# A change to a kernel

A Trainium2 kernel in Tile. Each change is traced through the code before it is run; then its result is given, and at the end why.

## The reference

~~~python
import jax
import jax.numpy as jnp
from jax import lax
import numpy as np
D_MODEL = 1024
BATCH = 1
SEQ = 1024
DEPTH = 1
GRID_W = 64
CTX_LEN = 256
N_HEADS = 8
HEAD_DIM = 64
ATTN_W = N_HEADS * HEAD_DIM
WIN_ROWS_MAX = 8
WIN_COLS = 16
FOURIER_GROUPS = 4
FOURIER_GROUP_DIM = 64
FOURIER_W = FOURIER_GROUPS * FOURIER_GROUP_DIM
CONV_W = 256
CONV_K = 31
N_BRANCHES = 3
NORM_EPS = 1e-6
IN_SIZES = (ATTN_W,) * 4 + (FOURIER_W,) * 2 + (CONV_W,) * 3 + (D_MODEL,) * N_BRANCHES
IN_W = sum(IN_SIZES)
kernel_name = 'hybrid_natten_fourier_conformer_prefix_block'
def rms_norm(x, g):
    xf = x.astype(jnp.float32)
    y = xf * lax.rsqrt(jnp.mean(xf * xf, axis=-1, keepdims=True) + NORM_EPS)
    return (y * g.astype(jnp.float32)).astype(x.dtype)
def layer_norm(x, g, b):
    xf = x.astype(jnp.float32)
    xc = xf - jnp.mean(xf, axis=-1, keepdims=True)
    var = jnp.mean(xc * xc, axis=-1, keepdims=True)
    y = xc * lax.rsqrt(var + NORM_EPS) * g.astype(jnp.float32) + b.astype(jnp.float32)
    return y.astype(x.dtype)
def split_in(p):
    return jnp.split(p, np.cumsum(IN_SIZES)[:-1].tolist(), axis=-1)
def heads(t):
    return t.reshape(t.shape[0], t.shape[1], N_HEADS, HEAD_DIM)
def context_attention(q, k, v):
    s = jnp.einsum('bqhd,bkhd->bhqk', q, k, preferred_element_type=jnp.float32) * (HEAD_DIM ** -0.5)
    p = jax.nn.softmax(s, axis=-1).astype(v.dtype)
    return jnp.einsum('bhqk,bkhd->bqhd', p, v)
def neighbourhood_attention(q, k, v, k_ctx, v_ctx, rpb):
    B, S, H, Dh = q.shape
    rows = S // GRID_W
    kr = min(WIN_ROWS_MAX, rows)
    nw = kr * WIN_COLS
    scale = Dh ** -0.5
    cols = jnp.arange(GRID_W)
    col_start = jnp.clip(cols - WIN_COLS // 2, 0, GRID_W - WIN_COLS)
    key_cols = col_start[:, None] + jnp.arange(WIN_COLS)
    dc_idx = key_cols - cols[:, None] + (WIN_COLS - 1)
    q_rows = jnp.moveaxis(q.reshape(B, rows, GRID_W, H, Dh), 1, 0)
    def one_row(args):
        r, q_r = args
        row_start = jnp.clip(r - kr // 2, 0, rows - kr)
        key_rows = row_start + jnp.arange(kr)
        tok = (key_rows[None, :, None] * GRID_W + key_cols[:, None, :]).reshape(-1)
        k_w = jnp.take(k, tok, axis=1).reshape(B, GRID_W, nw, H, Dh)
        v_w = jnp.take(v, tok, axis=1).reshape(B, GRID_W, nw, H, Dh)
        dr_idx = key_rows - r + (WIN_ROWS_MAX - 1)
        bias = rpb[:, dr_idx[None, :, None], dc_idx[:, None, :]].reshape(H, GRID_W, nw)
        s_win = jnp.einsum('bqhd,bqkhd->bhqk', q_r, k_w, preferred_element_type=jnp.float32) * scale + bias
        s_ctx = jnp.einsum('bqhd,blhd->bhql', q_r, k_ctx, preferred_element_type=jnp.float32) * scale
        p = jax.nn.softmax(jnp.concatenate([s_win, s_ctx], axis=-1), axis=-1).astype(v.dtype)
        return (jnp.einsum('bhqk,bqkhd->bqhd', p[..., :nw], v_w)
                + jnp.einsum('bhql,blhd->bqhd', p[..., nw:], v_ctx))
    out = lax.map(one_row, (jnp.arange(rows), q_rows))
    return jnp.moveaxis(out, 0, 1).reshape(B, S, H, Dh)
def fourier_mix(u):
    B, N, _ = u.shape
    ug = u.astype(jnp.float32).reshape(B, N, FOURIER_GROUPS, FOURIER_GROUP_DIM)
    f = jnp.fft.fftn(ug, axes=(1, 3), norm='ortho').real
    return f.reshape(B, N, FOURIER_W).astype(u.dtype)
def conv_module(c_a, c_b, w_dw, b_dw, ln_g, ln_b, w_pw):
    u = c_a * jax.nn.sigmoid(c_b)
    u = lax.conv_general_dilated(u, w_dw[:, None, :], window_strides=(1,),
                                 padding=[(CONV_K // 2, CONV_K // 2)],
                                 dimension_numbers=('NWC', 'WIO', 'NWC'),
                                 feature_group_count=CONV_W) + b_dw
    u = jax.nn.silu(layer_norm(u, ln_g, ln_b))
    return u @ w_pw
def branch_tail(attn_o, g_a, u_f, g_f, c_a, c_b, g_c, s_a, s_f, s_c,
                w_four, conv_dw, conv_db, ln_g, ln_b, w_pw, p_attn, p_four, p_conv, w_out):
    B, N = attn_o.shape[:2]
    y_a = (attn_o.reshape(B, N, ATTN_W) * jax.nn.silu(g_a)) @ p_attn
    y_f = ((fourier_mix(u_f) @ w_four) * jax.nn.silu(g_f)) @ p_four
    y_c = (conv_module(c_a, c_b, conv_dw, conv_db, ln_g, ln_b, w_pw) * jax.nn.silu(g_c)) @ p_conv
    merged = jax.nn.sigmoid(s_a) * y_a + jax.nn.sigmoid(s_f) * y_f + jax.nn.sigmoid(s_c) * y_c
    return merged @ w_out
def setup_inputs(seed: int = 0) -> dict:
    key = jax.random.key(seed)
    ks = jax.random.split(key, 20)
    def nrm(k, shape, s):
        return jax.random.normal(k, shape, jnp.float32) * s
    return {
        'x': nrm(ks[0], (BATCH, SEQ, D_MODEL), 1.0),
        'c': nrm(ks[1], (BATCH, D_MODEL), 1.0),
        'ctx': nrm(ks[2], (BATCH, CTX_LEN, D_MODEL), 1.0),
        'c_ctx': nrm(ks[3], (D_MODEL,), 1.0),
        'w_mod': nrm(ks[4], (DEPTH, D_MODEL, 3 * D_MODEL), 0.5 * D_MODEL ** -0.5),
        'b_mod': nrm(ks[5], (DEPTH, 3 * D_MODEL), 0.01),
        'g_pre': 1.0 + nrm(ks[6], (DEPTH, D_MODEL), 0.02),
        'g_post': 1.0 + nrm(ks[7], (DEPTH, D_MODEL), 0.02),
        'w_in': nrm(ks[8], (DEPTH, D_MODEL, IN_W), D_MODEL ** -0.5),
        'rpb': nrm(ks[9], (DEPTH, N_HEADS, 2 * WIN_ROWS_MAX - 1, 2 * WIN_COLS - 1), 0.5),
        'w_four': nrm(ks[10], (DEPTH, FOURIER_W, FOURIER_W), FOURIER_W ** -0.5),
        'conv_dw': nrm(ks[11], (DEPTH, CONV_K, CONV_W), CONV_K ** -0.5),
        'conv_db': nrm(ks[12], (DEPTH, CONV_W), 0.01),
        'conv_ln_g': 1.0 + nrm(ks[13], (DEPTH, CONV_W), 0.02),
        'conv_ln_b': nrm(ks[14], (DEPTH, CONV_W), 0.01),
        'w_pw': nrm(ks[15], (DEPTH, CONV_W, CONV_W), CONV_W ** -0.5),
        'p_attn': nrm(ks[16], (DEPTH, ATTN_W, D_MODEL), ATTN_W ** -0.5),
        'p_four': nrm(ks[17], (DEPTH, FOURIER_W, D_MODEL), FOURIER_W ** -0.5),
        'p_conv': nrm(ks[18], (DEPTH, CONV_W, D_MODEL), CONV_W ** -0.5),
        'w_out': nrm(ks[19], (DEPTH, D_MODEL, D_MODEL), D_MODEL ** -0.5),
    }
def reference(x, c, ctx, c_ctx, w_mod, b_mod, g_pre, g_post, w_in, rpb, w_four,
              conv_dw, conv_db, conv_ln_g, conv_ln_b, w_pw, p_attn, p_four, p_conv, w_out):
    sc = jax.nn.silu(c)
    sc_ctx = jax.nn.silu(c_ctx)
    for l in range(DEPTH):
        tail_w = (w_four[l], conv_dw[l], conv_db[l], conv_ln_g[l], conv_ln_b[l], w_pw[l],
                  p_attn[l], p_four[l], p_conv[l], w_out[l])
        shift, scale, gate = jnp.split(sc @ w_mod[l] + b_mod[l], 3, axis=-1)
        shift_c, scale_c, gate_c = jnp.split(sc_ctx @ w_mod[l] + b_mod[l], 3, axis=-1)
        h = rms_norm(x, g_pre[l]) * (1.0 + scale[:, None, :]) + shift[:, None, :]
        hc = rms_norm(ctx, g_pre[l]) * (1.0 + scale_c) + shift_c
        update_ctx = l < DEPTH - 1
        if update_ctx:
            qc, kc, vc, *rest_c = split_in(hc @ w_in[l])
        else:
            kc, vc = jnp.split(hc @ w_in[l][:, ATTN_W:3 * ATTN_W], 2, axis=-1)
        kc, vc = heads(kc), heads(vc)
        q, k, v, *rest = split_in(h @ w_in[l])
        attn = neighbourhood_attention(heads(q), heads(k), heads(v), kc, vc, rpb[l])
        y = branch_tail(attn, *rest, *tail_w)
        x = x + gate[:, None, :] * rms_norm(y, g_post[l])
        if update_ctx:
            attn_c = context_attention(heads(qc), kc, vc)
            yc = branch_tail(attn_c, *rest_c, *tail_w)
            ctx = ctx + gate_c * rms_norm(yc, g_post[l])
    return x
_drawn_inputs = setup_inputs
def setup_inputs(seed=0):
    import zlib
    import numpy as np
    out = dict(_drawn_inputs(seed))
    spreads = {}
    factors = {'b_mod': 5.172,
     'g_pre': 6.523,
     'g_post': 25.982,
     'rpb': 5.323,
     'conv_db': 50.985,
     'conv_ln_g': 39.654,
     'conv_ln_b': 64.0}
    for name, (base, spread) in spreads.items():
        noise = np.random.default_rng([zlib.crc32(name.encode()), seed]).standard_normal(out[name].shape)
        drawn = base * np.exp(spread * noise) if base else spread * noise
        out[name] = jnp.asarray(drawn.astype(out[name].dtype))
    for name, factor in factors.items():
        out[name] = (out[name] * factor).astype(out[name].dtype)
    return out
~~~

## The kernel

This version passes the check below. Parts that the changes do not touch are left out, as marked.

~~~python
import math
from contextlib import ExitStack
import numpy as np
import concourse.bass as bass
import concourse.tile as tile
from concourse import mybir
from concourse._compat import with_exitstack
from concourse.masks import make_identity
F32 = mybir.dt.float32
F32R = mybir.dt.float32r
BF16 = mybir.dt.bfloat16
AF = mybir.ActivationFunctionType
ALU = mybir.AluOpType
PSUM = bass.MemoryType.PSUM
DRAM = bass.MemoryType.DRAM
P = 128
D = 1024
T = 1024
TC = 256
KT = D // P
EPS = 1e-6
NEG = -1.0e30
GW = 64
ROWS = T // GW
# ... lines 25 to 29 left out
Q0, K0, V0, GA0, UF0, GF0, CA0, CB0, GC0, SA0, SF0, SC0 = (
# ... lines 31 to 36 left out
def f32(ap):
    return ap.bitcast(F32)
@with_exitstack
def block_kernel(ctx: ExitStack, tc: tile.TileContext, x, ctxt, cvec, cctx, wmodt, wgate,
                 rows2, cols, w_in, rpbp, w_four, w_pw, pst, w_out, masks, bdc, bds, dcos, dsin, out):
    nc = tc.nc
    pe, act, dve, pool, sp = nc.tensor, nc.scalar, nc.vector, nc.gpsimd, nc.sync
    def after(later, earlier):
        tc.add_manual_dep(later.ins, earlier.ins.name,
                          mybir.DependencyInfo(mybir.DependencyClass.NoSync, mybir.DependencyReason.DATA),
                          reason="issue order")
    def pools(stack, **kw):
# ... lines 49 to 55 stand in the diff
    wp = ctx.enter_context(tc.tile_pool(name="wp", bufs=2))
    hstack = ctx.enter_context(ExitStack())
    hp = pools(hstack, name="hp", bufs=1)
    colt = cst.tile([P, NCOL], F32, name="colt")
    sp.dma_start(colt, cols)
    ident = cst.tile([P, P], F32, name="ident")
    make_identity(nc, ident)
    mhalf = cst.tile([P, 1], F32, name="mhalf")
    pool.memset(mhalf, -0.5)
    ones = cst.tile([P, P], F32, name="ones")
# ... lines 66 to 73 stand in the diff
    held = []
    state = {"raw": 0, "spl": 0}
    def wreq(ap, k, n, parts=1):
        wq.append([ap, k, n, None, None, None, parts])
        return len(wq) - 1
    def emit_raw(i):
        while state["raw"] <= min(i, len(wq) - 1):
            e = wq[state["raw"]]
            t = wp.tile([P, e[1], e[2]], F32, tag="raw", bufs=2, name=f"raw{state['raw']}")
            sp.dma_start(t, e[0])
            e[3] = t
            state["raw"] += 1
    def emit_split(i):
        while state["spl"] <= min(i, len(wq) - 1):
# ... lines 88 to 93 stand in the diff
                ks = slice(i * e[1] // e[6], (i + 1) * e[1] // e[6])
                ops = split(e[3][:, ks], e[4][:, ks], e[5][:, ks])
                for op, prev in zip(ops, held):
                    after(op, prev)
            state["spl"] += 1
    def wget(i):
        emit_split(i)
        emit_raw(i + 1)
        emit_split(i + 1)
        emit_raw(i + 2)
        return wq[i][4], wq[i][5]
    def wcol(c0, parts=1):
        return wreq(w_in[:, c0:c0 + P].rearrange("(k p) c -> p k c", p=P), KT, P, parts)
    def mm3(ps, wh, wl, mh, ml, start, stop, **kw):
        pe.matmul(ps, wh, mh, start=start, stop=False, **kw)
        pe.matmul(ps, wh, ml, start=False, stop=False, **kw)
        pe.matmul(ps, wl, mh, start=False, stop=stop, **kw)
    def tokens_half(pm, wh, wl, half):
        ps = pm.tile([P, 512], F32, tag="m", name="ps")
        s = slice(half * 512, half * 512 + 512)
        for k in range(KT):
            mm3(ps, wh[:, k], wl[:, k], hh[k][:, s], hl[k][:, s], k == 0, k == KT - 1)
            if k % 2 == 1 and k < KT - 1:
                yield None
        yield ps
    def run(gen):
        ps = None
        for v in gen:
            if v is not None:
                ps = v
        return ps
    st = ExitStack()
    stm = ExitStack()
    p0 = pools(stm, name="p0", bufs=1)
    pz = pools(stm, name="pz", bufs=2)
    ps0 = pools(st, name="ps0", bufs=1, space=PSUM)
    pst0 = pools(st, name="pst0", bufs=2, space=PSUM)
    def silu_row(src, tag):
        r = pz.tile([P, D], F32, tag="wmod", name=f"sr_{tag}", bufs=NB)[0:1]
        sp.dma_start(r, src)
# ... lines 134 to 153 left out
        for s, dst in ((0, sv[:, kt:kt + 1]), (1, m)):
# ... lines 155 to 188 left out
        w0[k] = [pz.tile([P, 384], F32R, tag=f"w0{x}", name=f"w0{x}", bufs=3) for x in "hl"]
# ... lines 190 to 196 left out
        act.activation(h32, tp, AF.Identity, scale=av[:, k:k + 1], bias=sv[:, k:k + 1])
# ... lines 198 to 207 left out
    for k in range(KT):
# ... lines 209 to 218 left out
        else:
            for h in range(2):
                if k + 1 < KT:
                    held = h_part(k + 1, h)
                c_part(k, h)
        if k >= LAG:
            after(modulation(k - LAG, xrow, avc, svc)[0], mods[min(k + 1, KT - 1)])
    for k in range(KT - LAG, KT):
        modulation(k, xrow, avc, svc)
    stm.close()
# ... lines 229 to 233 left out
    i_s = [[0, 0, 0] for _ in range(8)]
    i_v, i_kc, i_dft = [[0, 0], [0, 0]], [0] * 4, [[0, 0], [0, 0]]
    i_uf = [wcol(UF0 + c * P, 4) for c in range(2)]
    i_cb1 = wcol(CB0 + P)
    for n in range(2):
        i_v[n] = [wv(n, 0), wv(n, 1)]
        i_kc[2 * n] = wcol(K0 + 2 * n * P)
        i_kc[2 * n + 1] = wcol(K0 + (2 * n + 1) * P)
    for n in range(4):
        i_dft[n // 2][n % 2] = wdft((dcos, dsin)[n % 2], n // 2)
        if n < 3:
            i_s[n][1] = wcol(SF0 + n * P, 2)
    i_gf = [wcol(GF0 + c * P, 2) for c in range(2)]
    i_k, i_q, i_ga = [0] * 4, [0] * 4, [0] * 4
    i_k[0], i_q[0] = wcol(K0), wcol(Q0)
    i_s[3][1] = wcol(SF0 + 3 * P)
    i_gc = [wcol(GC0 + c * P) for c in range(2)]
    i_k[1] = wcol(K0 + P)
    i_p = [0] * 8
    plan = [["q1", "s0", "s1", "s2"], ["k2", "q2", "g0", "s3"], ["k3", "q3", "g1", "s4"],
            ["g2", "s5", "s6", "s7"]]
    for what in sum(plan, []) + ["g3"]:
        n = int(what[1])
        if what[0] == "k":
            i_k[n] = wcol(K0 + n * P)
        elif what[0] == "q":
            i_q[n] = wcol(Q0 + n * P)
        elif what[0] == "g":
# ... lines 262 to 271 stand in the diff
    sb = ExitStack()
    cva = pools(sb, name="cva", bufs=1, side="right")
    gt = pools(sb, name="gt", bufs=2, side="right")
    su = ExitStack()
    cv = pools(su, name="cv", bufs=1, side="right")
    u = [cv.tile([P, T + CONV_K - 1], F32, name=f"u{c}") for c in range(2)]
    cacc = [cva.tile([P, T], F32, name=f"cacc{c}") for c in range(2)]
    for c in range(2):
        pool.memset(u[c][:, 0:PADL], 0.0)
        pool.memset(u[c][:, PADL + T:], 0.0)
    def glu(c, h, ca, cb):
        th = gt.tile([P, 512], F32, tag="gth", name="th")
        act.activation(th, cb, AF.Tanh, scale=0.5)
        s = slice(PADL + h * 512, PADL + h * 512 + 512)
        dve.scalar_tensor_tensor(out=u[c][:, s], in0=th, scalar=1.0, in1=ca, op0=ALU.add, op1=ALU.mult)
    dwt = cst.tile([P, 2 * CONV_K], F32, name="dwt")
    dve.tensor_scalar(out=dwt, in0=colt[:, COL_DW:COL_DW + 2 * CONV_K], scalar1=0.5, scalar2=None, op0=ALU.mult)
    def conv_gen(c):
        for k in range(CONV_K):
            w = dwt[:, c * CONV_K + k:c * CONV_K + k + 1]
            if k == 0:
                dve.tensor_scalar(out=cacc[c], in0=u[c][:, 0:T], scalar1=w,
                                  scalar2=colt[:, COL_DB + c:COL_DB + c + 1], op0=ALU.mult, op1=ALU.add)
            else:
                tc.keep_in_program_order(dve.scalar_tensor_tensor(
                    out=cacc[c], in0=u[c][:, k:k + T], scalar=w, in1=cacc[c], op0=ALU.mult, op1=ALU.add))
            yield
# ... lines 299 to 301 left out
    for h in range(2):
        act.copy(ca1[h], c_ps[1][h])
    st.close()
    def conv_all():
        for c in range(2):
            yield from conv_gen(c)
    conv = conv_all()
    def taps(n):
        for _ in range(n):
            next(conv, None)
    man = ctx.enter_context(ExitStack())
    man.enter_context(tc.manual_schedule(engines={mybir.EngineType.PE}))
    emit_split(0)
    held = []
# ... lines 316 to 322 left out
    yf = [hcp.tile([P, T], F32, name=f"yf{m}") for m in range(2)]
# ... lines 324 to 327 left out
    pm = pools(bs, name="pmb", bufs=6, space=PSUM)
# ... lines 329 to 333 left out
    def gate_tile(wi, pmx, tmp, pre, post):
        wh, wl = wget(wi)
        for h in range(2):
            for ps in tokens_half(pmx, wh, wl, h):
                if ps is None:
                    yield
            th = tmp.tile([P, 512], F32, tag="gth", name="th")
            act.activation(th, ps, AF.Tanh, scale=0.5)
            dve.scalar_tensor_tensor(out=th, in0=th, scalar=1.0, in1=ps, op0=ALU.add, op1=ALU.mult)
            s = slice(h * 512, h * 512 + 512)
            pool.tensor_tensor(out=post(s), in0=pre(s), in1=th, op=ALU.mult)
            yield
    def col_tile(wi, use):
        wh, wl = wget(wi)
# ... lines 348 to 352 left out
    def value_part(ch, wi, tiles):
        wh, wl = wget(i_v[ch][wi])
# ... lines 355 to 372 left out
    def context_keys(p):
        wh, wl = wget(i_kc[p])
        ps = pm.tile([P, 256], F32, tag="m", name="ps")
# ... lines 376 to 381 left out
    def dft_part(ch, i, eo):
        wh, wl = wget(i_dft[ch][i])
        eo.append(pm.tile([P, 2, 256], F32, tag="m", name="eo"))
        for m in range(2):
            ms = slice(m * P, (m + 1) * P)
            for k in range(4):
                mm3(eo[i][:, m], ae[i][0][:, k, ms], ae[i][1][:, k, ms], wh[:, k], wl[:, k], k == 0, k == 3)
            yield
        if i == 0:
            return
        for m in range(2):
# ... lines 393 to 397 left out
            dve.tensor_tensor(out=yf[m][:, b:b + 256], in0=es, in1=pso, op=ALU.subtract)
            if ch == 0:
                dve.tensor_tensor(out=yf[m][:, T - 1:T - 256:-1], in0=es[:, 1:], in1=pso[:, 1:], op=ALU.add)
            else:
                dve.tensor_tensor(out=yf[m][:, T - 256:T - 512:-1], in0=es, in1=pso, op=ALU.add)
                pool.tensor_copy(yf[m][:, 512:513], edge[m][:, 1:2])
    def put_th(row):
        def use(h, v):
            th = gt.tile([P, 512], F32, tag="gth", name="th")
            act.activation(th, v, AF.Tanh, scale=0.5)
            sp.dma_start(thd[row][:, h * 512:h * 512 + 512], th)
        return use
    hb2 = {}
    def main_b():
        for c in range(2):
            yield from col_tile(i_uf[c], lambda h, v: act.copy(uts[c][:, h * 512:h * 512 + 512], v))
        yield from col_tile(i_cb1, lambda h, v: glu(1, h, ca1[h], v))
        for ch in range(2):
            tiles = [pm.tile([P, 2, 256], F32, tag="m", name="ps") for _ in range(5)]
            for wi in range(2):
                yield from value_part(ch, wi, tiles)
            for p in range(2):
                yield from context_keys(2 * ch + p)
        for n in range(4):
            if n % 2 == 0:
                eo = []
            yield from dft_part(n // 2, n % 2, eo)
            if n < 3:
# ... lines 426 to 432 stand in the diff
        for _ in range(n):
            next(main, None)
            tap["acc"] += tap["rate"]
            while tap["acc"] >= 1.0:
                tap["acc"] -= 1.0
                taps(1)
    cxs = ExitStack()
    cx = pools(cxs, name="cx", bufs=1)
    cz = pools(cxs, name="cz", bufs=2)
    cts = [normed(ctxt, i, cx, cz, "junk") for i in range(2)]
    adv(8)
    for k in range(KT):
# ... lines 445 to 449 left out
        act.activation(h32, tp, AF.Identity, scale=avc[:, k:k + 1], bias=svc[:, k:k + 1])
        split(h32, ch_[k], cl_[k])
    cxs.close()
    tap["rate"] = 0.7
    fs_ = ExitStack()
    bp = pools(fs_, name="bp", bufs=1)
    b2 = pools(fs_, name="b2", bufs=2)
    hb2["p"] = b2
    def half_load(src, shape, tag, bp, b2, rtag=None):
        r = b2.tile(shape, F32, tag=rtag or f"cr{tag}", name=f"r_{tag}", bufs=2 if rtag else 1)
        sp.dma_start(r, src)
        hi = bp.tile(shape, F32R, name=f"h_{tag}")
        lo = bp.tile(shape, F32R, name=f"l_{tag}")
        split(r, hi, lo)
        return hi, lo
    wfh, wfl = half_load(w_four.rearrange("(k p) c -> p k c", p=P), [P, 2, 256], "wf", bp, b2)
# ... lines 466 to 468 left out
    def fold(c):
# ... lines 470 to 472 left out
        rev = ut[:, T - 1:512:-1]
        dve.tensor_tensor(out=e32[:, 1:], in0=ut[:, 1:512], in1=rev, op=ALU.add)
# ... lines 475 to 483 left out
    def fold_alt(c):
# ... lines 485 to 490 left out
        ah, al = bp.tile([P, 2], F32R, name=f"ah{c}"), bp.tile([P, 2], F32R, name=f"al{c}")
# ... lines 492 to 508 left out
    for si, (f, nm) in enumerate(((ef, "a"), (of, "b"))):
# ... lines 510 to 523 left out
        ps = pt_.tile([P, 2], F32, tag="t", name="ps")
# ... lines 525 to 532 left out
    for _ in main:
# ... lines 534 to 542 left out
    at = ExitStack()
# ... lines 544 to 548 left out
    pm = pools(at, name="pmc", bufs=2, space=PSUM)
# ... lines 550 to 555 left out
    def k_tile(p):
        kst = a1.tile([P, 2, T], F32R, tag="kst", name="kst", bufs=2)
        wh, wl = wget(i_k[p])
        for h in range(2):
            for v in tokens_half(pm, wh, wl, h):
                if v is not None:
                    put_k(kst, v, slice(h * 512, h * 512 + 512))
                yield
        kv[p] = [kst, [], None]
    def q_tile(p):
        wh, wl = wget(i_q[p])
        for h in range(2):
            qd = a1.tile([P, 2, 2, 4, P], F32R, tag="qd", name="qd", bufs=3)
            for v in tokens_half(pm, wh, wl, h):
                if v is None:
                    yield
                    continue
                for h_, (a, b) in enumerate(((0, 64), (64, 0))):
                    src = v[a:a + 64].rearrange("p (r j c) -> p j r c", r=8, j=4)
                    def dst(q0, hl_):
                        return qd[q0:q0 + 64, hl_, h_, :, ::-1].rearrange("p j (r c) -> p j r c", r=8)
                    act.copy(dst(a, 0), src)
                    act.copy(dst(b, 0), src)
                    dve.tensor_tensor(out=dst(a, 1), in0=src, in1=f32(dst(a, 0)), op=ALU.subtract)
                    dve.tensor_tensor(out=dst(b, 1), in0=src, in1=f32(dst(a, 0)), op=ALU.subtract)
                yield
            kv[p][1].append(qd)
        vc = a1.tile([P, 2, 256], F32R, tag="vc", name="vc", bufs=2)
        sp.dma_start(f32(vc), vd[T:T + TC, p * 256:(p + 1) * 256].rearrange("(b p) e -> p b e", p=P))
        kv[p][2] = vc
    lx = ExitStack()
    bp = pools(lx, name="bp2", bufs=1)
    b2 = pools(lx, name="b4", bufs=2)
    def main_l():
        yield from k_tile(0)
        yield from q_tile(0)
# ... lines 592 to 598 stand in the diff
    tap["rate"] = 0.0
    adv(2)
    pwh, pwl = half_load(w_pw.rearrange("(k p) c -> p k c", p=P), [P, 2, 256], "pw", bp, b2, "lnq")
    o32_ = bp.tile([P, P], F32, name="o32_")
    pool.memset(o32_, 1.0 / 256.0)
    omat = bp.tile([P, P], F32R, name="omat")
    act.copy(omat, o32_)
    yc = [bp.tile([P, T], F32, name=f"yc{m}") for m in range(2)]
    vs8 = bp.tile([P, 8], F32, name="vs8")
    halves = [slice(h * 512, h * 512 + 512) for h in range(2)]
    def split_ln(src):
        hi = b2.tile([P, 512], F32R, tag="lnh", name="hi", bufs=4)
        lo = b2.tile([P, 512], F32R, tag="lnl", name="lo", bufs=4)
        split(src, hi, lo)
# ... lines 613 to 615 left out
    for h, s in enumerate(halves):
# ... lines 617 to 621 left out
        for c in range(2):
            dve.tensor_tensor(out=cacc[c][:, s], in0=cacc[c][:, s], in1=mean, op=ALU.subtract)
            t = b2.tile([P, 512], F32, tag="lnq", name="t")
            act.activation(t, cacc[c][:, s], AF.Square)
            sqs[h].append(split_ln(t))
    for h in range(2):
        adv(4)
        pv_ = psc.tile([P, 4, 2], F32, tag="sc", name="pv_")
        for t in range(4):
            ts_ = slice(t * P, (t + 1) * P)
# ... lines 632 to 634 left out
        dve.tensor_scalar(out=vs8[:, 4 * h:4 * h + 4], in0=pv_[:, :, 0], scalar1=EPS, scalar2=None, op0=ALU.add)
    rs8 = bp.tile([P, 8], F32, name="rs8")
    pool.tensor_tensor(out=rs8, in0=vs8, in1=mhalf[:, 0:1].to_broadcast([P, 8]), op=ALU.pow)
    sp.dma_start(rsd.rearrange("o (t p) -> p (o t)", p=P), rs8)
    rsb = bp.tile([P, T], F32, name="rsb")
    sp.dma_start(rsb, dap(rsd[0:1, 0:1], 0, [[0, P], [1, T]]))
    adv(7)
    zz = []
    for h, s in enumerate(halves):
        zz.append([])
        for c in range(2):
            z = cacc[c][:, s]
            dve.tensor_tensor(out=z, in0=z, in1=rsb[:, s], op=ALU.mult)
            th = b2.tile([P, 512], F32, tag="lnt", name="th")
            act.activation(th, z, AF.Tanh, scale=hb[:, c:c + 1], bias=hb[:, 2 + c:3 + c])
            dve.tensor_scalar(out=z, in0=z, scalar1=colt[:, COL_LG + c:COL_LG + c + 1],
                              scalar2=colt[:, COL_LB + c:COL_LB + c + 1], op0=ALU.mult, op1=ALU.add)
            dve.scalar_tensor_tensor(out=z, in0=th, scalar=1.0, in1=z, op0=ALU.add, op1=ALU.mult)
            zz[h].append(split_ln(z))
    for h, s in enumerate(halves):
        adv(4)
        for m in range(2):
            ms = slice(m * P, (m + 1) * P)
            ps = psw.tile([P, 512], F32, tag="sw", name="ps")
            for c in range(2):
                mm3(ps, pwh[:, c, ms], pwl[:, c, ms], *zz[h][c], c == 0, c == 1)
            act.activation(yc[m][:, s], ps, AF.Copy, scale=0.5)
    for _ in main:
        pass
    lx.close()
# ... lines 665 to 671 stand in the diff
        for h in range(2):
            for v in tokens_half(pm, wh, wl, h):
                if v is not None:
                    th = a2.tile([P, 512], F32, tag="gth", name="th")
                    act.activation(th, v, AF.Tanh, scale=0.5)
# ... lines 677 to 683 stand in the diff
        for h_ in range(2):
            for ty, dc in ((0, 0), (1, -8)):
                t = a1.tile([P, 12, 32], F32, tag="braw", name="braw", bufs=5)
                dr = 0 if a == 0 else -4
                off = (2 * p + h_) * RPB_ROWS * RPB_PITCH + (RPB_R0 + dr) * RPB_PITCH + dc
                sp.dma_start(t.rearrange("p a b -> p (a b)"),
                             dap(rpbp, off, [[RPB_PITCH, 8], [1, 16], [1, 384]]))
                raws[(p, a, h_, ty)] = t
    live = {}
    def scores(p, a, j, h_):
# ... lines 694 to 696 left out
        r0 = 4 * a
        if h_ == 0:
            vt = a2.tile([P, 3, 256], F32R, tag="vt", name="vt", bufs=2)
            for g in range(3):
                sp.dma_start(f32(vt[0:4 * W, g]),
                             dap(vd[0:1, 0:1], ((r0 + 4 * g) * GW + C) * D + p * 256,
                                 [[GW * D, 4], [D, W], [1, 256]]))
            live["vt", p, a, j] = vt
            live["sc"] = psc.tile([P, 2, 256], F32, tag="sc", name="pcs")
        pcs = live["sc"][:, h_]
        bias = a2.tile([P, 12, W], F32, tag="bias", name="bias")
        m_ = a * 3 + MJ[j]
        pool.tensor_tensor(out=bias, in0=raws[(p, a, h_, 0 if j == 0 else 1)][:, :, 0:W],
                           in1=mk[:, m_, 0:n].rearrange("p (r w) -> p r w", w=W), op=ALU.add)
        pw_ = psw.tile([P, n], F32, tag="sw", name="pw_")
        mov = kst[:, h_].rearrange("p (r c) -> p r c", c=GW)[:, r0:r0 + 12, C:C + W]
# ... lines 713 to 718 left out
        mx = a2.tile([P, 2], F32, tag="mx", name="mx", bufs=3)
        dve.tensor_reduce(out=mx[:, 0:1], in_=pcs, axis=mybir.AxisListType.X, op=ALU.max)
        sb_ = a2.tile([P, n], F32, tag="sb", name="sb_")
        dve.tensor_tensor_reduce(out=sb_, in0=pw_, in1=bias.rearrange("p r w -> p (r w)"), scale=1.0,
                                 scalar=mx[:, 0:1], op0=ALU.add, op1=ALU.max, accum_out=mx[:, 1:2])
        nm = a2.tile([P, 1], F32, tag="nm", name="nm", bufs=3)
# ... lines 725 to 734 left out
    def turn(p, a, j, h_):
        W = WJ[j]
        n, kw = 12 * W, 4 * W
        pr = live.pop(("pr", p, a, j, h_))
        tp = ppt.tile([P, 8, P], F32, tag="tp", name="tp")
        for b in range(5):
            src = pr[:, b * kw:(b + 1) * kw] if b < 3 else pr[:, n + (b - 3) * P:n + (b - 2) * P]
            pe.transpose(tp[0:(kw if b < 3 else P), b], src, ident)
        pt = a2.tile([P, 5, 2, P], F32R, tag="pt", name="pt")
        for (q, b0, b1) in (((P, 0, 5),) if W == 32 else ((kw, 0, 3), (P, 3, 5))):
            act.copy(pt[0:q, b0:b1, 0], tp[0:q, b0:b1])
            dve.tensor_tensor(out=pt[0:q, b0:b1, 1], in0=tp[0:q, b0:b1], in1=f32(pt[0:q, b0:b1, 0]),
                              op=ALU.subtract)
        live["pt", p, a, j, h_] = pt
    def weighted(p, a, j, h_):
        vc = kv[p][2]
        kw = 4 * WJ[j]
        vt, pt = live["vt", p, a, j], live.pop(("pt", p, a, j, h_))
        if h_ == 0:
            live["pv"] = ppv.tile([P, 2, 2, P], F32, tag="pv", name="pv")
            live["t"] = (a2.tile([P, 256], F32, tag="pvs", name="s_"), a2.tile([P, 256], F32, tag="pvt", name="t_"))
        o = live["pv"][:, h_].rearrange("p a b -> p (a b)")
# ... lines 757 to 760 left out
        s_, t_ = live["t"]
        lo_, hi_ = ((64, 0), (0, 64))[h_]
        act.copy(s_[hi_:hi_ + 64], o[lo_:lo_ + 64])
        dve.tensor_tensor(out=t_[hi_:hi_ + 64], in0=o[hi_:hi_ + 64], in1=s_[hi_:hi_ + 64], op=ALU.add)
        if h_ == 0:
            return
        dst = attn[p].rearrange("p (r c) -> p r c", c=GW)[:, 8 * a:8 * a + 8, 16 * j:16 * j + 16]
        pool.tensor_tensor(out=dst, in0=t_[:, 0:P][:, ::-1].rearrange("p (r c) -> p r c", c=16),
                           in1=t_[:, P:2 * P][:, ::-1].rearrange("p (r c) -> p r c", c=16), op=ALU.add)
    bias_base(0, 0)
    def fill_pair(p):
        for what in plan[p]:
            yield from FILL[what[0]](int(what[1]))
    units = [(p, a, j, h_) for p in range(4) for a in range(2) for j in range(4) for h_ in range(2)]
    cur, left = iter(()), 0
    for i, (p, a, j, h_) in enumerate(units):
        n = i % 16
        if n == 0:
# ... lines 779 to 784 stand in the diff
                bias_base(*nx)
        share = -(-left // (16 - n))
        left -= share
        def fill(m):
            for _ in range(m):
                next(cur, None)
        scores(p, a, j, h_)
# ... lines 792 to 797 left out
    for _ in cur:
        pass
    last = ga_tile(3)
    next(last)
    weighted(*units[-2])
    turn(*units[-1])
    for _ in range(3):
        next(last)
    weighted(*units[-1])
    for _ in last:
# ... lines 808 to 869 stand in the diff
    for k in range(KT):
        wh, wl = wget(i_o1[k // 2])
        for t in range(8):
            ts_ = slice(t * P, (t + 1) * P)
            mm3(p1[t], mh[k][:, ts_], ml[k][:, ts_], wh[:, k % 2], wl[:, k % 2], k == 0, k == KT - 1)
        r = o2.tile([P, 512], F32, tag="wor", name="r")
        sp.dma_start(r, w_out[k * P:(k + 1) * P, 512:1024])
        split(r, woh[:, k], wol[:, k], dve)
    csil = cst.tile([P, KT], F32, name="csil")
    cth = cst.tile([P, KT], F32, name="cth")
    act.activation(cth, colt[:, COL_C:COL_C + KT], AF.Tanh, scale=0.5)
    dve.scalar_tensor_tensor(out=csil, in0=cth, scalar=1.0, in1=colt[:, COL_C:COL_C + KT], op0=ALU.add, op1=ALU.mult)
    gacc = op.tile([P, D], F32, name="gacc")
    for k in range(KT):
        gw = o2.tile([P, D], F32, tag="xo", name="gw")
        sp.dma_start(gw, wgate[k * P:(k + 1) * P, :])
        if k == 0:
            dve.tensor_scalar(out=gacc, in0=gw, scalar1=csil[:, 0:1], scalar2=None, op0=ALU.mult)
        else:
            dve.scalar_tensor_tensor(out=gacc, in0=gw, scalar=csil[:, k:k + 1], in1=gacc, op0=ALU.mult, op1=ALU.add)
    grow = []
    for i in range(2):
        t = o2.tile([P, D], F32, tag="xo", name="grow")
        sp.dma_start(t, dap(rows2, i * D, [[0, P], [1, D]]))
        grow.append(t)
    ggb = op.tile([P, D], F32, name="ggb")
    ys, s1 = [], []
    for t in range(8):
        y = op.tile([P, 512], F32, name=f"y{t}")
        dve.tensor_copy(y, p1[t])
# ... lines 900 to 902 left out
        ys.append(y)
        s1.append(ss)
    for h in range(2):
        s = slice(h * 512, h * 512 + 512)
        ps = pso.tile([P, 512], F32, name=f"po{6 + h}")
        pe.matmul(ps, ones, gacc[:, s], start=True, stop=True)
        dve.scalar_tensor_tensor(out=ggb[:, s], in0=ps, scalar=0.5, in1=grow[0][:, s], op0=ALU.mult, op1=ALU.add)
        pool.tensor_tensor(out=ggb[:, s], in0=ggb[:, s], in1=grow[1][:, s], op=ALU.mult)
    for t in range(8):
        pool.tensor_tensor(out=ys[t], in0=ys[t], in1=ggb[:, 0:512], op=ALU.mult)
    for t in range(8):
        ts_ = slice(t * P, (t + 1) * P)
        xt = o2.tile([P, D], F32, tag="xo", name="xt")
        sp.dma_start(xt, x[ts_, :])
        ps = pso.tile([P, 512], F32, name=f"po{t}")
        for k in range(KT):
            mm3(ps, mh[k][:, ts_], ml[k][:, ts_], woh[:, k], wol[:, k], k == 0, k == KT - 1)
        sq = o2.tile([P, 512], F32, tag="osq", name="sq")
        act.activation(sq, ps, AF.Square, accum_out=s1[t][:, 1:2])
        v = o2.tile([P, 1], F32, tag="ov", name="v")
        dve.tensor_tensor(out=v, in0=s1[t][:, 0:1], in1=s1[t][:, 1:2], op=ALU.add)
        dve.tensor_scalar(out=v, in0=v, scalar1=1.0 / D, scalar2=16.0 * EPS, op0=ALU.mult, op1=ALU.add)
        rs = o2.tile([P, 1], F32, tag="or", name="rs")
        pool.tensor_tensor(out=rs, in0=v, in1=mhalf, op=ALU.pow)
        yg = o2.tile([P, 512], F32, tag="yg", name="yg")
        dve.tensor_tensor(out=yg, in0=ps, in1=ggb[:, 512:], op=ALU.mult)
        o = o2.tile([P, D], F32, tag="oo", name="o")
        for h, src in ((0, ys[t]), (1, yg)):
            s = slice(h * 512, h * 512 + 512)
            dve.scalar_tensor_tensor(out=o[:, s], in0=src, scalar=rs, in1=xt[:, s], op0=ALU.mult, op1=ALU.add)
# ... lines 933 to 938 stand in the diff
        for jt, (j, W, C) in enumerate(((0, 24, 0), (1, 32, 8), (3, 24, 40))):
            v = m[:, a * 3 + jt, :12 * W].reshape(8, 16, 12, W)
            for r in range(8):
                rs = min(max(8 * a + r - 4, 0), ROWS - 8) - 4 * a
                for c in range(16):
                    cs = min(max(16 * j + c - 8, 0), GW - 16) - C
                    v[7 - r, 15 - c, rs:rs + 8, cs:cs + 16] = 0.0
    return m
def _constants():
# ... lines 948 to 952 left out
    for i in range(2):
        s = slice(64 * i, 64 * i + 64)
        bc[s, s], bs[s, s] = np.cos(pd) / 256.0, np.sin(pd) / 256.0
    return [a.astype(np.float32) for a in (bc, bs, np.cos(ph), np.sin(ph))]
def kernel(**inputs):
    import concourse.bacc as bacc
    from concourse.bass_utils import run_bass_kernel_spmd
    g = {k: np.asarray(v) for k, v in inputs.items()}
    def col(v, n):
        return v.reshape(n, P).T
# ... lines 963 to 967 left out
    arrays = {
        "x": g["x"][0], "ctx": g["ctx"][0], "c": g["c"], "c_ctx": g["c_ctx"][None],
        "wmodt": wm[:, :2 * D].T, "wgate": wm[:, 2 * D:],
        "rows2": np.stack([bm[2 * D:], g["g_post"][0]])[None],
        "cols": np.concatenate([col(bm[:D], 8), col(bm[D:2 * D], 8), col(g["g_pre"][0], 8), col(g["c"][0], 8),
                                col(g["conv_db"][0], 2), col(g["conv_ln_g"][0], 2), col(g["conv_ln_b"][0], 2),
                                dw[:, :P].T, dw[:, P:].T], axis=1),
# ... lines 975 to 980 left out
    for name, a in arrays.items():
        a = np.ascontiguousarray(a)
        feed[f"in_{name}_dram"] = a
        aps.append(nc.dram_tensor(f"in_{name}_dram", a.shape, mybir.dt.from_np(a.dtype), kind="ExternalInput").ap())
# ... lines 985 to 989 left out
~~~

## The check

Each version is built for the chip and then run in the instruction-level simulator with its race detector on. The run must end, and the outputs must be finite and agree with the reference within bounds. A version can fail by a data race, a semaphore race, a deadlock, NaN or inf, wrong values, a read of memory that it has not written, or a refusal by the build. The simulator fills memory that was never written with NaN and refuses most reads of bytes that still belong to an earlier tile. Tile gives a tile its slot at its first write; tiles of one tag take their slots in the order in which the code first writes them, while other ready work may be reordered; a deadlock over slots is found when the kernel is built.

## Change 1, to the kernel above

~~~diff
--- before.py
+++ after.py
@@ -49,7 +49,7 @@
         return stack.enter_context(tc.tile_pool(reuse_waits="tile", **kw))
     dpool = ctx.enter_context(tc.tile_pool(name="dpool", bufs=1, space=DRAM))
     vd = dpool.tile([T + TC, D], F32, name="vd")
-    fcd = dpool.tile([4, P, T], F32, name="fcd")
+    fcd = dpool.tile([8, P, T], F32, name="fcd")
     thd = dpool.tile([16, P, T], F32, name="thd")
     rsd = dpool.tile([1, T], F32, name="rsd")
     cst = ctx.enter_context(tc.tile_pool(name="cst", bufs=1))
@@ -66,8 +66,8 @@
     pool.memset(ones, 1.0)
     hb = cst.tile([P, 4], F32, name="hb")
     dve.tensor_scalar(out=hb, in0=colt[:, COL_LG:COL_LG + 4], scalar1=0.5, scalar2=None, op0=ALU.mult)
-    hh = [hp.tile([P, T], F32R, name=f"hh{k}") for k in range(KT)]
-    hl = [hp.tile([P, T], F32R, name=f"hl{k}") for k in range(KT)]
+    hh = [hp.tile([P, T], F32R, tag=f"hh{k}", name=f"hh{k}") for k in range(KT)]
+    hl = [hp.tile([P, T], F32R, tag=f"hl{k}", name=f"hl{k}") for k in range(KT)]
     def split(src, hi, lo, lo_eng=None):
         return act.copy(hi, src), (lo_eng or pool).tensor_tensor(out=lo, in0=src, in1=f32(hi), op=ALU.subtract)
     wq = []
@@ -88,6 +88,9 @@
             j = state["spl"]
             emit_raw(j)
             e = wq[j]
+            if e[6] == 0:
+                state["spl"] += 1
+                continue
             e[4] = wp.tile([P, e[1], e[2]], F32R, tag="whi", name=f"whi{j}")
             e[5] = wp.tile([P, e[1], e[2]], F32R, tag="wlo", name=f"wlo{j}")
             for i in range(e[6]):
@@ -262,10 +265,11 @@
             i_ga[n] = wcol(GA0 + n * P)
         else:
             i_s[n][2] = wcol(SC0 + n * P)
+    pairs = []
+    i_f = [wcol(SF0 + d * P) for d in (4, 5)]
+    for b, d in [(1, 6)] + [(0, d) for d in range(0, 8, 2)]:
+        pairs.append((b, d, [wcol((SA0, SF0)[b] + (d + i) * P, 0) for i in range(2)]))
     for d in range(8):
-        i_s[d][0] = wcol(SA0 + d * P)
-        if d > 3:
-            i_s[d][1] = wcol(SF0 + d * P)
         i_p[d] = wreq(pst[:, d * P:(d + 1) * P].rearrange("(k p) c -> p k c", p=P), KT, P)
     i_o1 = [wreq(w_out[kk * 256:(kk + 1) * 256, 0:512].rearrange("(k p) c -> p k c", p=P), 2, 512)
             for kk in range(4)]
@@ -426,7 +430,7 @@
                 yield from col_tile(i_s[n][1], put_th(8 + n))
         for m in range(2):
             yield from gate_tile(i_gf[m], pm, gt, lambda s: yf[m][:, s], lambda s: yf[m][:, s])
-            sp.dma_start(fcd[m], yf[m])
+            sp.dma_start(fcd[4 + m], yf[m])
     main = main_b()
     tap = {"rate": 0.0, "acc": 0.0}
     def adv(n):
@@ -592,7 +596,7 @@
         yield from col_tile(i_s[3][1], put_th(11))
         for m in range(2):
             yield from gate_tile(i_gc[m], pm, gt, lambda s: yc[m][:, s], lambda s: yc[m][:, s])
-            sp.dma_start(fcd[2 + m], yc[m])
+            sp.dma_start(fcd[6 + m], yc[m])
         yield from k_tile(1)
     pt_ = psw
     main = main_l()
@@ -665,7 +669,7 @@
     sb.close()
     ao_stack = ExitStack()
     aop = pools(ao_stack, name="aop", bufs=1, side="right")
-    attn = [aop.tile([P, T], F32, name=f"attn{p}") for p in range(4)]
+    attn = [aop.tile([P, T], F32, tag="attn", name="attn0", bufs=2)]
     a2 = pools(at, name="a2", bufs=2)
     def s_tile(d):
         wh, wl = wget(i_s[d][2])
@@ -677,7 +681,8 @@
                     sp.dma_start(thd[d][:, h * 512:h * 512 + 512], th)
                 yield
     def ga_tile(p):
-        return gate_tile(i_ga[p], pm, a2, lambda s: attn[p][:, s], lambda s: attn[p][:, s])
+        yield from gate_tile(i_ga[p], pm, a2, lambda s: attn[p][:, s], lambda s: attn[p][:, s])
+        sp.dma_start(fcd[p], attn[p])
     FILL = {"k": k_tile, "q": q_tile, "s": s_tile, "g": ga_tile}
     raws = {}
     def bias_base(p, a):
@@ -779,6 +784,8 @@
             for _ in cur:
                 pass
             cur, left = fill_pair(p), 8 * len(plan[p])
+            if p > 0:
+                attn.append(aop.tile([P, T], F32, tag="attn", name=f"attn{p}", bufs=2))
         if j == 0 and h_ == 0:
             nx = (p, 1) if a == 0 else (p + 1, 0)
             if nx[0] < 4:
@@ -808,62 +815,185 @@
         pass
     at.close()
     fx.close()
+    ao_stack.close()
+    ms_ = ExitStack()
+    mp = pools(ms_, name="mp", bufs=1, side="right")
+    mg = [mp.tile([P, T], F32, name=f"mg{d}") for d in range(8)]
     ds = ExitStack()
     gp = pools(ds, name="gp", bufs=1)
-    d2 = pools(ds, name="d2", bufs=2)
-    ms_ = ExitStack()
-    gh = [gp.tile([P, T], F32R, name=f"gh{k}") for k in range(KT)]
-    gl = [gp.tile([P, T], F32R, name=f"gl{k}") for k in range(KT)]
-    for k in range(4):
-        split(attn[k], gh[k], gl[k], dve)
-    ao_stack.close()
-    mp = pools(ms_, name="mp", bufs=1, side="right")
-    mg = [mp.tile([P, T], F32, name=f"mg{d}") for d in range(8)]
-    for k in range(4):
+    d2 = pools(ds, name="d2", bufs=8)
+    pm = pools(ds, name="pmd", bufs=8, space=PSUM)
+    def tmp(name):
+        return d2.tile([P, 512], F32, tag="tmp", name=name)
+    def slot(i, name):
+        return gp.tile([P, T], F32R, tag=f"g{i}", name=name)
+    H = (slice(0, 512), slice(512, 1024))
+    tsum = {n: [slot(4 * i + j, f"t{n}{j}") for j in range(4)] for i, n in enumerate((2, 3, 4))}
+    bop = {(1, 1): [(hh[k][:, H[0]], hl[k][:, H[0]]) for k in range(4)],
+           (2, 1): [(hh[4 + k][:, H[0]], hl[4 + k][:, H[0]]) for k in range(4)],
+           (2, 2): [(hh[4 + k][:, H[1]], hl[4 + k][:, H[1]]) for k in range(4)],
+           1: [(hh[k][:, H[1]], hl[k][:, H[1]]) for k in range(4)]}
+    for n in (2, 3, 4):
+        bop[n] = [(tsum[n][k // 2][:, H[k % 2]], tsum[n][2 + k // 2][:, H[k % 2]]) for k in range(4)]
+    def h_sums():
+        for k in range(4):
+            (b11, l11), (b12, l12), (b21, l21), (b22, l22) = (
+                [f32(v) for v in bop[i][k]] for i in ((1, 1), 1, (2, 1), (2, 2)))
+            t1, t2, t3 = tmp("t1"), tmp("t2"), tmp("t3")
+            for eng, t, steps in ((dve, t1, ((b12, b11, ALU.subtract), (t1, l12, ALU.add), (t1, l11, ALU.subtract))),
+                                  (pool, t3, ((b22, b12, ALU.subtract), (t3, l22, ALU.add), (t3, l12, ALU.subtract))),
+                                  (dve, t2, ((b22, t1, ALU.subtract), (t2, l22, ALU.add)))):
+                for i0, i1, o in steps:
+                    eng.tensor_tensor(out=t, in0=i0, in1=i1, op=o)
+            for n, t in ((1, t1), (2, t2), (3, t3)):
+                split(t, *bop[n][k], dve)
+            pool.tensor_tensor(out=t2, in0=b21, in1=t2, op=ALU.subtract)
+            pool.tensor_tensor(out=t2, in0=t2, in1=l21, op=ALU.add)
+            split(t2, *bop[4][k], dve)
+    ops = {}
+    def prep(n):
+        b, d, idx = pairs[n]
+        emit_raw(idx[1])
+        r0, r1 = wq[idx[0]][3], wq[idx[1]][3]
+        a11, a12, a21, a22 = r0[:, 0:4], r0[:, 4:8], r1[:, 0:4], r1[:, 4:8]
+        def wtile(nm):
+            return [wp.tile([P, KT, P], F32R, tag=t, name=f"{nm}{n}") for t in ("whi", "wlo")]
+        def put(name, src, hl_, j):
+            dst = [v[:, 4 * j:4 * j + 4] for v in hl_]
+            split(src, *dst, dve)
+            ops[n, name] = dst
+        c0 = wtile("c0")
+        put("a11", a11, c0, 0)
+        put("a12", a12, c0, 1)
+        s = [tmp(f"s{i}").rearrange("p (k c) -> p k c", k=4) for i in range(4)]
+        pool.tensor_tensor(out=s[0], in0=a21, in1=a22, op=ALU.add)
+        pool.tensor_tensor(out=s[1], in0=s[0], in1=a11, op=ALU.subtract)
+        c1 = [slot(12 + i, f"c1{n}").rearrange("p (k c) -> p k c", k=8) for i in range(2)]
+        c3 = slot(14, f"c3{n}").rearrange("p (h k c) -> p h k c", h=2, k=4)
+        put("s1", s[0], c1, 0)
+        put("s2", s[1], c1, 1)
+        pool.tensor_tensor(out=s[2], in0=a11, in1=a21, op=ALU.subtract)
+        pool.tensor_tensor(out=s[3], in0=a12, in1=s[1], op=ALU.subtract)
+        c2 = wtile("c2")
+        put("s3", s[2], c2, 0)
+        put("s4", s[3], c2, 1)
+        split(a22, c3[:, 0], c3[:, 1], dve)
+        ops[n, "a22"] = [c3[:, 0], c3[:, 1]]
+        emit_raw(idx[1] + 2)
+    def product(ps, n, a, b, start):
+        ah, al = ops[n, a]
+        for k in range(4):
+            mm3(ps, ah[:, k], al[:, k], *bop[b][k], start and k == 0, k == 3, skip_group_check=True)
+    def bank(name):
+        return pm.tile([P, 512], F32, tag="m", name=name)
+    def snap(ps, eng, name):
+        t = tmp(name)
+        if eng is act:
+            act.copy(t, ps)
+        else:
+            dve.tensor_copy(t, ps)
+        return t
+    def emit_th(row, h, src):
+        th = tmp("th")
+        act.activation(th, src, AF.Tanh, scale=0.5)
+        sp.dma_start(row[:, H[h]], th)
+    def emit_gate(n, i, h, src):
+        b, d, _ = pairs[n]
+        s = H[h]
+        if b == 0:
+            act.activation(mg[d + i][:, s], src, AF.Tanh, scale=0.5)
+        else:
+            emit_th(thd[8 + d + i], h, src)
+    def add(eng, a, b, name):
+        t = tmp(name)
+        eng.tensor_tensor(out=t, in0=a, in1=b, op=ALU.add)
+        return t
+    px = {}
+    def step(n, what):
+        if what == "p1":
+            px[n, "x"] = bank("x")
+            product(px[n, "x"], n, "a11", (1, 1), True)
+            px[n, "s1"] = snap(px[n, "x"], act, "s1")
+        elif what == "p2":
+            y = bank("y")
+            product(y, n, "a12", (2, 1), True)
+            emit_gate(n, 0, 0, add(dve, px[n, "s1"], y, "c11"))
+        elif what == "p5":
+            px[n, "z"] = bank("z")
+            product(px[n, "z"], n, "s1", 1, True)
+            px[n, "s5"] = snap(px[n, "z"], act, "s5")
+        elif what == "p6":
+            product(px[n, "x"], n, "s2", 2, False)
+            px[n, "s2"] = snap(px[n, "x"], dve, "u2")
+        elif what == "p7":
+            product(px[n, "x"], n, "s3", 3, False)
+            u3 = snap(px[n, "x"], dve, "u3")
+            emit_gate(n, 1, 1, add(pool, u3, px[n, "s5"], "c22"))
+        elif what == "p3":
+            product(px[n, "z"], n, "s4", (2, 2), False)
+            emit_gate(n, 0, 1, add(dve, px[n, "s2"], px[n, "z"], "c12"))
+        elif what == "p3z":
+            px[n, "y3"] = bank("y3")
+            product(px[n, "y3"], n, "s4", (2, 2), True)
+        elif what == "p3e":
+            v = add(pool, px[n, "s2"], px[n, "s5"], "u4")
+            emit_gate(n, 0, 1, add(dve, v, px[n, "y3"], "c12"))
+        elif what == "p4":
+            product(px[n, "x"], n, "a22", 4, False)
+            emit_gate(n, 1, 0, px[n, "x"])
+    h_sums()
+    for i, w in enumerate(i_f):
+        wh, wl = wget(w)
         for h in range(2):
-            s = slice(h * 512, h * 512 + 512)
-            t = d2.tile([P, 512], F32, tag="fc", name="t", bufs=4)
+            emit_th(thd[12 + i], h, run(tokens_half(pm, wh, wl, h)))
+    prep(0)
+    NP = len(pairs)
+    for n in range(NP):
+        if n == 0:
+            seq = ("p1", "p2", "p3z", "p5", "p6", "p7", "p3e", "p4")
+        else:
+            seq = ("p1", "p5", "p6", "p2", "p7", "p3", "p4")
+        for i, w in enumerate(seq):
+            step(n, w)
+            if i == 3 and n + 1 < NP:
+                prep(n + 1)
+    order = [4, 5, 6, 7, 0, 1, 2, 3, 8, 9, 10, 11, 12, 13, 14, 15]
+    gh, gl = [], []
+    for k in range(8):
+        gh.append(slot(order[2 * k], f"gh{k}"))
+        gl.append(slot(order[2 * k + 1], f"gl{k}"))
+        for s in H:
+            t = tmp("gin")
             sp.dma_start(t, fcd[k][:, s])
-            split(t, gh[4 + k][:, s], gl[4 + k][:, s], dve)
-    pm = pools(ds, name="pmd", bufs=8, space=PSUM)
-    ths = {}
-    def gates(d):
-        for b in range(3):
-            live = b == 0 or (b == 1 and d > 3)
-            if live:
-                wh, wl = wget(i_s[d][b])
-            for h in range(2):
-                s = slice(h * 512, h * 512 + 512)
-                th = mg[d][:, s] if b == 0 else d2.tile([P, 512], F32, tag=f"th{b}{h}", name="th", bufs=1)
-                if live:
-                    act.activation(th, run(tokens_half(pm, wh, wl, h)), AF.Tanh, scale=0.5)
-                else:
-                    sp.dma_start(th, thd[d + 8 * (b == 1)][:, s])
-                ths[d, b, h] = th
+            split(t, gh[k][:, s], gl[k][:, s], dve)
+    mh = [hp.tile([P, T], F32R, tag=f"hh{k}", name=f"mh{k}") for k in range(KT)]
+    ml = [hp.tile([P, T], F32R, tag=f"hl{k}", name=f"ml{k}") for k in range(KT)]
     def project(d):
         wh, wl = wget(i_p[d])
+        th = {}
         for h in range(2):
-            s = slice(h * 512, h * 512 + 512)
+            for b in (1, 2):
+                th[b, h] = tmp("th")
+                sp.dma_start(th[b, h], thd[d + 8 * (b == 1)][:, H[h]])
+        for h in range(2):
+            s = H[h]
+            th[0, h] = mg[d][:, s]
             for b, (k0, k1) in enumerate(((0, 4), (4, 6), (6, 8))):
-                ps = pm.tile([P, 512], F32, tag="m", name="ps")
+                ps = bank("ps")
                 for k in range(k0, k1):
                     mm3(ps, wh[:, k], wl[:, k], gh[k][:, s], gl[k][:, s], k == k0, k == k1 - 1)
-                th = ths[d, b, h]
-                dve.scalar_tensor_tensor(out=th, in0=th, scalar=1.0, in1=ps, op0=ALU.add, op1=ALU.mult)
+                t = th[b, h]
+                dve.scalar_tensor_tensor(out=t, in0=t, scalar=1.0, in1=ps, op0=ALU.add, op1=ALU.mult)
                 if b > 0:
-                    pool.tensor_tensor(out=mg[d][:, s], in0=mg[d][:, s], in1=th, op=ALU.add)
+                    pool.tensor_tensor(out=mg[d][:, s], in0=mg[d][:, s], in1=t, op=ALU.add)
+            split(mg[d][:, s], mh[d][:, s], ml[d][:, s], dve)
     for d in range(8):
-        gates(d)
         project(d)
     ds.close()
-    hstack.close()
     fs = ExitStack()
     op = pools(fs, name="op", bufs=1)
     o2 = pools(fs, name="o2", bufs=2)
     pso = pools(fs, name="pso", bufs=1, space=PSUM)
-    mh = [op.tile([P, T], F32R, name=f"mh{k}") for k in range(KT)]
-    ml = [op.tile([P, T], F32R, name=f"ml{k}") for k in range(KT)]
-    held = [split(mg[k], mh[k], ml[k], dve)[0] for k in range(KT)][6:7]
     p1 = [pso.tile([P, 512], F32, name=f"po{t}") for t in range(8)]
     woh = op.tile([P, KT, 512], F32R, name="woh")
     wol = op.tile([P, KT, 512], F32R, name="wol")
@@ -933,6 +1063,7 @@
             sp.dma_start(out[ts_, s], o[:, s])
     fs.close()
     ms_.close()
+    hstack.close()
 def _masks():
     m = np.full((P, 6, 384), NEG, np.float32)
     for a in range(2):
~~~

### Trace

1. The diff, in order.
- `fcd` grows from 4 to 8 DRAM rows.
- `hh`/`hl` get explicit tags `hh{k}`/`hl{k}` in `hp` (bufs 1).
- `emit_split` skips entries with `e[6] == 0`.
- The queue now ends with `i_f` (SF0 blocks 4, 5), ten parts-0 entries in `pairs`, `i_p`, `i_o1`.
- `yf` goes to `fcd[4+m]`, `yc` to `fcd[6+m]`.
- `attn` becomes tag `attn`, bufs 2, and `ga_tile` stores to `fcd[p]`.
- The tail gets `mp`, `gp` (slots g0..g15), `d2` tag `tmp` bufs 8, `pmd` with 8 banks, `h_sums`, `prep`, `product`, `step`, and `mh`/`ml` in the `hh`/`hl` tags.
- `hstack` closes last.

2. `fcd` rows. Writers: `fcd[p]` for p=0..3, `fcd[4+m]` for 4, 5 and `fcd[6+m]` for 6, 7. The reader `fcd[k]`, k=0..7, comes after all of them in the code. `project` uses k ranges (0,4), (4,6), (6,8) for attention, Fourier and convolution, so the rows match.

3. `attn` with two slots. `attn[1]` is appended at p=1. g0 is in `plan[1]`, so `attn[0]` is gated and stored during p=1. `attn[2]` arrives at p=2, after `for _ in cur` drains the p=1 fill, so every access to `attn[0]` is already in the code. `attn[3]` takes the slot of `attn[1]` after g1 in p=2. g2 runs in p=3 and g3 last. The late `weighted` of a previous pair writes `attn[p]` of that pair, which is still live. No fault here.

4. Weight queue. Let a be the index of `i_f[0]`. The pairs are a+2..a+11, `i_p` a+12..a+19, `i_o1` a+20..a+23. `wget(a)` loads raw a+2, and `wget(a+1)` skips its split, then loads raw a+3. Those take the two raw slots of a and a+1, whose splits are already issued. `prep(0)` reads both and ends with `emit_raw(a+5)`. `prep(4)` reads a+10, a+11 and loads a+12, a+13. `wget(a+12)` steps `spl` from a+3 over the empty entries and splits a+12. Then `emit_raw(a+14)` reuses the slot of a+12 after its split. No raw tile is lost.

5. Can `prep(n+1)` deadlock on slots? For n=0 it is traced after p5, while p6 still reads `c1` (g12, g13), p7 reads `c2`, and p4 reads `c3` (g14). The new tiles wait for those matmuls. Does any of them need something behind the wait? p6 needs x, free after snap s1. p7 needs snap u2, one `tmp`. At that point `tmp` holds s5 and s0..s3 of prep(1), five of eight, so u2 fits, and u3 is the seventh. After p6, s0 and s1 can drain into `c1`; after p7, s2 and s3 can drain into `c2`. For n=2 (p1, p5, p6, p2, prep, p7, p3, p4), `c1` is already free, and `c2` waits only for p7 and p3, whose inputs are complete. The last trip, n=4, has no prep. No cycle appears.

6. Algebra of the pairs. S1=A21+A22, S2=S1-A11, S3=A11-A21, S4=A12-S2. T1=B12-B11, T3=B22-B12, T2=B22-T1, and the fourth sum is B21-T2. x holds P1, then P1+P6, then +P7, then +A22(B21-T2), which is C21. z holds P5 then +P3, and u2+z gives C12. u3+s5 gives C22, and P1+P2 gives C11. For n=0, u2+s5+y3 is the same C12. The row and half indices passed to `emit_gate` agree.

7. Accumulation. x gets `start=True` once, then matmuls without it. The Trainium skill's PSUM page says a matmul without `first_mm` adds where the bit is set, that a last flag changes nothing, and that Scalar or Vector accesses do not alter the bits. Each x, y, z has its own bank of eight. The snaps are ordinary tracked reads.

8. Engine legality: `add(pool, u3, s5)` and `add(pool, s2, s5)` read SBUF snaps, and Pool never takes PSUM. The slot views (1024 = 8·128 = 2·4·128) fit the operands.

9. Space. Tail: hp 64, gp 64, mp 32, wp 24 and d2 16 KiB make 200 KiB. The old tail had gh/gl 64, fc 8, th 8 and the same others, also 200 KiB. The later phase moves 64 KiB of `mh`/`ml` from `op` to `hp`. There is no growth.

10. In-place sums: who reads `hh` after `h_sums`? `bop[1]` is `(hh[k][:, H[1]], hl[k][:, H[1]])` for k=0..3. In `h_sums`, `for n, t in ((1, t1), ...): split(t, *bop[n][k], dve)` stores T1=B12-B11 there. Columns 512..1023 of `hh[0..3]`/`hl[0..3]` then no longer hold h. t1 and t3 read the old b12 first, so the sums are right.

11. The call order is `h_sums()`, then `for i, w in enumerate(i_f)` with `run(tokens_half(pm, wh, wl, h))`, then `prep(0)`. `tokens_half` reads `hh[k][:, s]`, `hl[k][:, s]` for k=0..7, with s = 512..1023 at h=1. For h=0, columns 0..511 are untouched and the gate is right. For h=1, k=0..3 supplies B12-B11 and k=4..7 supplies B22. Could the matmuls see the older contents? Tile records the read after the write in traced order, so the dependence enforces T1. No copy of B12 exists under another name.

12. Effect. The sum lacks W·B11, a term of the same order as the gate input. The wrong tanh goes to `thd[12]` and `thd[13]`, columns 512..1023. `project(4)` and `project(5)` read them as the Fourier gate, so 256 of 1024 merged channels are wrong for 512 tokens. `w_out` spreads this over every output column of those tokens, and `g_post` has a spread factor near 26. The convolution branch is larger than the Fourier one, so the error is roughly several percent of the update, far above the rounding of three-product splits. All values stay finite, since tanh bounds the gate.

13. Remaining places. `mh[d]` takes `hh{d}` only after all pair products. `gh` slots follow the last readers of T2..T4 and the c tiles. Pools close in nesting order on each side.

14. Weighing: the slot waits in step 5 resolve, and space and legality hold. The overwritten T1 half read by the two `i_f` tiles occurs on every schedule, as an ordered read of wrong data. The forecast is a run that ends with finite but wrong outputs for tokens 512..1023.

Verdict before the run: it gives wrong values (chance of passing: 4 in 100).

### Result

The version gave wrong values.

~~~text
output 0 (1, 1024, 1024): relative error 2.981e-02 (under 2e-2 is asked for); farthest at (0, 814, 903): 5.125117778778076 for 9.156912803649902
~~~

## Trying a fix

Steps 10 to 12 found this fault. Output 0 has relative error 2.981e-02 against 2e-2, and its farthest point, token 814, lies in the predicted range 512..1023. A repair has to let both `i_f` tiles read `hh`/`hl` before `h_sums()` overwrites them.

~~~diff
--- before.py
+++ after.py
@@ -942,9 +942,9 @@
             product(px[n, "x"], n, "a22", 4, False)
             emit_gate(n, 1, 0, px[n, "x"])
-    h_sums()
     for i, w in enumerate(i_f):
         wh, wl = wget(w)
         for h in range(2):
             emit_th(thd[12 + i], h, run(tokens_half(pm, wh, wl, h)))
+    h_sums()
     prep(0)
     NP = len(pairs)
~~~

With the move, the four `tokens_half` calls read the unmodified h, and the splits into `bop[1]` wait for those matmuls. The four `th` tiles now take `tmp` slots before the sums; each is freed by its store, which needs nothing later, so no slot cycle follows. No tile is added and the total stays 200 KiB. The remaining risk is an error hidden below this one, such as rounding in the products, which seems small against 2e-2. Chance of passing: 91 in 100.

The patched version passed the check.

The patched version passed, but was not run on a chip. The patch cures the fault and keeps the whole change. Delaying only the four `bop[1]` splits until after the `tokens_half` calls, with the four `t1` tiles held until then, is another place to mend. The run did not measure rounding separately.

## Why change 1 failed

The rule that decides the case is that Tile keeps accesses that depend on each other in the order as written. An overwrite that stands before a read in the code is therefore obeyed, and neither the race detector nor the build has anything to object to. The rule comes from the code and from how Tile tracks accesses. Before the change, the tail only read `hh` and `hl`, and the merged halves had tiles of their own in `op`. A chip would compute the same wrong values.

The trace in hindsight. The forecast was right, and steps 10 and 11 decided it by setting the write to `bop[1]` against the later `tokens_half` reads.

Step 12's "The convolution branch is larger than the Fourier one" was not computed; its "several percent" met a measured 2.981e-02, against 2e-2 allowed.

The recounts hold: 256 channels, 512 tokens, ten parts-0 entries, and 200 KiB before and after. The first run settles that the build accepted the space and slots and that the values were finite, as steps 5, 9 and 12 expected. The pass of the patched version also bears out the algebra of step 6 within the bound.

To carry over. When a change stores derived operands over the tiles they were computed from, list every later reader of the original tiles, including a generic helper such as `tokens_half` that reads all k and both halves, and check that each one that still needs the original values comes before the overwrite in the code or reads a copy kept elsewhere.
